# Filler matmuls on the tensor engine between expert groups, with waits for the PSUM bank they overwrite

A Trainium2 kernel in raw Bass, reviewed for correctness before it was run.

## The reference

~~~python
import math
import jax, jax.numpy as jnp
from jax import lax
import numpy as np
D_MODEL = 1024
BATCH = 1
SEQ = 512
DEPTH = 1
ATTN_HEADS = 8
ATTN_KV_HEADS = 2
HEAD_DIM = 64
ATTN_WIDTH = ATTN_HEADS * HEAD_DIM
WINDOW = 128
ATTN_BLOCK = 128
N_BUCKETS = 32
MAX_DISTANCE = 128
SSD_HEADS = 8
SSD_HEAD_DIM = 64
SSD_INNER = SSD_HEADS * SSD_HEAD_DIM
SSD_STATE = 128
SSD_GROUPS = 2
SSD_CONV = 4
SSD_CHUNK = 128
MIX_WIDTH = ATTN_WIDTH + SSD_INNER
PEER_HEADS = 8
N_KEYS = 128
N_EXPERTS = N_KEYS * N_KEYS
PEER_KEY_DIM = 256
PEER_HALF = PEER_KEY_DIM // 2
PEER_TOPK = 16
PEER_BLOCK = 128
EPS = 1e-6
KV_COLS = ATTN_KV_HEADS * HEAD_DIM
XBC_COLS = SSD_INNER + 2 * SSD_GROUPS * SSD_STATE
OFF_K = ATTN_WIDTH
OFF_V = OFF_K + KV_COLS
OFF_Z = OFF_V + KV_COLS
OFF_XBC = OFF_Z + SSD_INNER
OFF_DT = OFF_XBC + XBC_COLS
IN_COLS = OFF_DT + SSD_HEADS
kernel_name = 'hymba_swa_ssd_peer_block'
def rms_norm(x, w):
    xf = x.astype(jnp.float32)
    y = xf * lax.rsqrt(jnp.mean(xf * xf, axis=-1, keepdims=True) + EPS)
    return (y * w.astype(jnp.float32)).astype(x.dtype)
def t5_bucket(dist):
    n = jnp.maximum(dist, 0)
    max_exact = N_BUCKETS // 2
    nf = jnp.maximum(n, 1).astype(jnp.float32)
    large = max_exact + (jnp.log(nf / max_exact) / math.log(MAX_DISTANCE / max_exact)
                         * (N_BUCKETS - max_exact)).astype(jnp.int32)
    large = jnp.minimum(large, N_BUCKETS - 1)
    return jnp.where(n < max_exact, n, large)
def sliding_window_attention(q, k, v, sinks, rel_bias):
    b, s = q.shape[0], q.shape[1]
    nb = s // ATTN_BLOCK
    grp = ATTN_HEADS // ATTN_KV_HEADS
    qb = q.reshape(b, nb, ATTN_BLOCK, ATTN_KV_HEADS, grp, HEAD_DIM)
    def band(t):
        tp = jnp.pad(t, ((0, 0), (ATTN_BLOCK, 0), (0, 0), (0, 0)))
        tp = tp.reshape(b, nb + 1, ATTN_BLOCK, ATTN_KV_HEADS, HEAD_DIM)
        return jnp.concatenate([tp[:, :-1], tp[:, 1:]], axis=2)
    kb, vb = band(k), band(v)
    scores = jnp.einsum('bnqhgd,bnkhd->bnhgqk', qb, kb).astype(jnp.float32) * (HEAD_DIM ** -0.5)
    qi = jnp.arange(ATTN_BLOCK)[:, None]
    kj = jnp.arange(2 * ATTN_BLOCK)[None, :]
    dist = qi + ATTN_BLOCK - kj
    in_window = (dist >= 0) & (dist < WINDOW)
    key_pos = jnp.arange(nb)[:, None, None] * ATTN_BLOCK - ATTN_BLOCK + kj[None]
    valid = in_window[None] & (key_pos >= 0)
    bias = rel_bias[t5_bucket(dist)].astype(jnp.float32)
    bias = bias.transpose(2, 0, 1).reshape(ATTN_KV_HEADS, grp, ATTN_BLOCK, 2 * ATTN_BLOCK)
    scores = jnp.where(valid[None, :, None, None], scores + bias, -jnp.inf)
    sink = sinks.astype(jnp.float32).reshape(ATTN_KV_HEADS, grp)[:, :, None, None]
    m = jnp.maximum(jnp.max(scores, axis=-1, keepdims=True), sink)
    p = jnp.exp(scores - m)
    denom = jnp.sum(p, axis=-1, keepdims=True) + jnp.exp(sink - m)
    probs = (p / denom).astype(v.dtype)
    out = jnp.einsum('bnhgqk,bnkhd->bnqhgd', probs, vb)
    return out.reshape(b, s, ATTN_WIDTH)
def causal_depthwise_conv(x, w, bias):
    kw = w.shape[0]
    y = lax.conv_general_dilated(x, w[:, None, :], window_strides=(1,), padding=[(kw - 1, 0)],
                                 dimension_numbers=('NWC', 'WIO', 'NWC'),
                                 feature_group_count=x.shape[-1])
    return y + bias
def ssd_scan(x, dt, A, Bm, Cm):
    f32 = jnp.float32
    b, s, h, p = x.shape
    c = s // SSD_CHUNK
    L = SSD_CHUNK
    g = SSD_GROUPS
    r = h // g
    X = (x.astype(f32) * dt[..., None]).reshape(b, c, L, g, r, p)
    a = (dt * A).reshape(b, c, L, g, r).transpose(0, 3, 4, 1, 2)
    a_cum = jnp.cumsum(a, axis=-1)
    Bg = Bm.astype(f32).reshape(b, c, L, g, -1)
    Cg = Cm.astype(f32).reshape(b, c, L, g, -1)
    seg = a_cum[..., :, None] - a_cum[..., None, :]
    causal = jnp.tril(jnp.ones((L, L), dtype=bool))
    Lmat = jnp.where(causal, jnp.exp(jnp.where(causal, seg, 0.0)), 0.0)
    CB = jnp.einsum('bclgn,bcsgn->bgcls', Cg, Bg)
    y_diag = jnp.einsum('bgrcls,bcsgrp->bclgrp', CB[:, :, None] * Lmat, X)
    decay_to_end = jnp.exp(a_cum[..., -1:] - a_cum).transpose(0, 3, 4, 1, 2)
    states = jnp.einsum('bclgn,bclgrp->bcgrpn', Bg, X * decay_to_end[..., None])
    chunk_decay = jnp.exp(a_cum[..., -1]).transpose(3, 0, 1, 2)
    def step(h_prev, inp):
        st, dec = inp
        return h_prev * dec[..., None, None] + st, h_prev
    h0 = jnp.zeros((b, g, r, p, Bg.shape[-1]), f32)
    _, prev_states = lax.scan(step, h0, (states.transpose(1, 0, 2, 3, 4, 5), chunk_decay))
    decay_from_start = jnp.exp(a_cum).transpose(0, 3, 4, 1, 2)
    y_off = jnp.einsum('bclgn,cbgrpn->bclgrp', Cg, prev_states) * decay_from_start[..., None]
    return (y_diag + y_off).reshape(b, s, h, p)
def hybrid_mixer(xn, w_in, conv_w, conv_b, dt_bias, a_log, d_skip, ssd_norm_w, sinks, w_out, rel_bias):
    b, s, _ = xn.shape
    proj = xn @ w_in
    q = proj[..., :OFF_K].reshape(b, s, ATTN_HEADS, HEAD_DIM)
    k = proj[..., OFF_K:OFF_V].reshape(b, s, ATTN_KV_HEADS, HEAD_DIM)
    v = proj[..., OFF_V:OFF_Z].reshape(b, s, ATTN_KV_HEADS, HEAD_DIM)
    z = proj[..., OFF_Z:OFF_XBC]
    xbc = proj[..., OFF_XBC:OFF_DT]
    dt_raw = proj[..., OFF_DT:]
    attn_out = sliding_window_attention(q, k, v, sinks, rel_bias)
    xbc = jax.nn.silu(causal_depthwise_conv(xbc, conv_w, conv_b))
    xs = xbc[..., :SSD_INNER].reshape(b, s, SSD_HEADS, SSD_HEAD_DIM)
    Bm = xbc[..., SSD_INNER:SSD_INNER + SSD_GROUPS * SSD_STATE].reshape(b, s, SSD_GROUPS, SSD_STATE)
    Cm = xbc[..., SSD_INNER + SSD_GROUPS * SSD_STATE:].reshape(b, s, SSD_GROUPS, SSD_STATE)
    dt = jax.nn.softplus(dt_raw.astype(jnp.float32) + dt_bias.astype(jnp.float32))
    A = -jnp.exp(a_log.astype(jnp.float32))
    y = ssd_scan(xs, dt, A, Bm, Cm) + d_skip.astype(jnp.float32)[:, None] * xs.astype(jnp.float32)
    y = y.reshape(b, s, SSD_INNER) * jax.nn.silu(z.astype(jnp.float32))
    ssd_out = rms_norm(y, ssd_norm_w).astype(xn.dtype)
    return jnp.concatenate([attn_out, ssd_out], axis=-1) @ w_out
def peer(xn, w_query, sub_keys1, sub_keys2, expert_down, expert_up):
    f32 = jnp.float32
    b, s, d = xn.shape
    q = (xn @ w_query).reshape(b, s, PEER_HEADS, 2, PEER_HALF).astype(f32)
    s1 = jnp.einsum('bshk,nk->bshn', q[..., 0, :], sub_keys1.astype(f32))
    s2 = jnp.einsum('bshk,nk->bshn', q[..., 1, :], sub_keys2.astype(f32))
    v1, i1 = lax.top_k(s1, PEER_TOPK)
    v2, i2 = lax.top_k(s2, PEER_TOPK)
    cand = (v1[..., :, None] + v2[..., None, :]).reshape(b, s, PEER_HEADS, PEER_TOPK * PEER_TOPK)
    cand_idx = (i1[..., :, None] * N_KEYS + i2[..., None, :]).reshape(b, s, PEER_HEADS, PEER_TOPK * PEER_TOPK)
    top_s, pos = lax.top_k(cand, PEER_TOPK)
    idx = jnp.take_along_axis(cand_idx, pos, axis=-1)
    gates = jax.nn.softmax(top_s, axis=-1)
    nblk = s // PEER_BLOCK
    def to_blocks(t):
        return t.reshape((b, nblk, PEER_BLOCK) + t.shape[2:]).swapaxes(0, 1)
    def eval_block(args):
        xb, ib, gb = args
        u = expert_down[ib]
        pre = jnp.einsum('bthkd,btd->bthk', u, xb).astype(f32)
        act = (jax.nn.gelu(pre, approximate=False) * gb).astype(xb.dtype)
        return jnp.einsum('bthk,bthkd->btd', act, expert_up[ib])
    out = lax.map(eval_block, (to_blocks(xn), to_blocks(idx), to_blocks(gates)))
    return out.swapaxes(0, 1).reshape(b, s, d)
def setup_inputs(seed: int = 0) -> dict:
    key = jax.random.key(seed)
    ks = jax.random.split(key, 20)
    f32 = jnp.float32
    nrm = lambda k, shape, scale: (jax.random.normal(k, shape, f32) * scale)
    dt0 = jnp.exp(jax.random.uniform(ks[5], (DEPTH, SSD_HEADS), f32)
                  * (math.log(0.1) - math.log(0.001)) + math.log(0.001))
    return {
        'x': nrm(ks[0], (BATCH, SEQ, D_MODEL), 1.0),
        'norm_mix': 1.0 + nrm(ks[1], (DEPTH, D_MODEL), 0.05),
        'w_in': nrm(ks[2], (DEPTH, D_MODEL, IN_COLS), D_MODEL ** -0.5),
        'conv_w': nrm(ks[3], (DEPTH, SSD_CONV, XBC_COLS), SSD_CONV ** -0.5),
        'conv_b': nrm(ks[4], (DEPTH, XBC_COLS), 0.02),
        'dt_bias': dt0 + jnp.log(-jnp.expm1(-dt0)),
        'a_log': jnp.log(jax.random.uniform(ks[6], (DEPTH, SSD_HEADS), f32, 1.0, 16.0)),
        'd_skip': 1.0 + nrm(ks[7], (DEPTH, SSD_HEADS), 0.1),
        'ssd_norm_w': 1.0 + nrm(ks[8], (DEPTH, SSD_INNER), 0.05),
        'attn_sinks': nrm(ks[9], (DEPTH, ATTN_HEADS), 1.0),
        'w_out': nrm(ks[10], (DEPTH, MIX_WIDTH, D_MODEL), MIX_WIDTH ** -0.5),
        'rel_bias': nrm(ks[11], (N_BUCKETS, ATTN_HEADS), 0.5),
        'norm_ffn': 1.0 + nrm(ks[12], (DEPTH, D_MODEL), 0.05),
        'w_query': nrm(ks[13], (DEPTH, D_MODEL, PEER_HEADS * PEER_KEY_DIM), D_MODEL ** -0.5),
        'sub_keys1': nrm(ks[14], (DEPTH, N_KEYS, PEER_HALF), PEER_HALF ** -0.5),
        'sub_keys2': nrm(ks[15], (DEPTH, N_KEYS, PEER_HALF), PEER_HALF ** -0.5),
        'expert_down': nrm(ks[16], (DEPTH, N_EXPERTS, D_MODEL), D_MODEL ** -0.5),
        'expert_up': nrm(ks[17], (DEPTH, N_EXPERTS, D_MODEL), PEER_HEADS ** -0.5),
        'norm_final': 1.0 + nrm(ks[18], (D_MODEL,), 0.05),
    }
def reference(x, norm_mix, w_in, conv_w, conv_b, dt_bias, a_log, d_skip, ssd_norm_w, attn_sinks,
              w_out, rel_bias, norm_ffn, w_query, sub_keys1, sub_keys2, expert_down, expert_up,
              norm_final):
    h = x
    for l in range(DEPTH):
        h = h + hybrid_mixer(rms_norm(h, norm_mix[l]), w_in[l], conv_w[l], conv_b[l], dt_bias[l],
                             a_log[l], d_skip[l], ssd_norm_w[l], attn_sinks[l], w_out[l], rel_bias)
        h = h + peer(rms_norm(h, norm_ffn[l]), w_query[l], sub_keys1[l], sub_keys2[l],
                     expert_down[l], expert_up[l])
    return rms_norm(h, norm_final)
_drawn_inputs = setup_inputs
def setup_inputs(seed=0):
    import zlib
    import numpy as np
    out = dict(_drawn_inputs(seed))
    spreads = {}
    factors = {'attn_sinks': 3.907}
    for name, (base, spread) in spreads.items():
        noise = np.random.default_rng([zlib.crc32(name.encode()), seed]).standard_normal(out[name].shape)
        drawn = base * np.exp(spread * noise) if base else spread * noise
        out[name] = __import__('jax').numpy.asarray(drawn.astype(out[name].dtype))
    for name, factor in factors.items():
        out[name] = (out[name] * factor).astype(out[name].dtype)
    return out
~~~

## The kernel before

This version passed the check below.

Parts that the change does not touch are left out, as marked.

~~~python
import itertools
import math
from contextlib import ExitStack
import numpy as np
import concourse.bass as bass
from concourse import mybir
ALU = mybir.AluOpType
ACT = mybir.ActivationFunctionType
AX = mybir.AxisListType
F32 = mybir.dt.float32
I32 = mybir.dt.int32
U32 = mybir.dt.uint32
P = 128
D = 1024
KT = D // P
SEQ = 512
NT = SEQ // P
HEADS, KV_HEADS, HD = 8, 2, 64
WINDOW = 128
N_BUCKETS, MAX_DISTANCE = 32, 128
SH, SP, SN, SG = 8, 64, 128, 2
SR = SH // SG
CONV = 4
XBC = SH * SP + 2 * SG * SN
NXB = XBC // P
PH, NK, TOPK = 8, 128, 16
SLOTS = PH * TOPK
NS = 4 * SLOTS
NQ = 4 * PH
EPS = 1e-6
NEG = -1e30
LOWEST = -3.0e38
LW = 3 * P
RING = 5
VW = P + SH
S_VD = NXB
S_K = NXB + 1
S_Q = NXB + 2
STEPS = NXB + 6
NBLK = NXB + 9
HEAD_ORDER = (0, 1, 4, 5, 2, 3, 6, 7)
RING_E = 10
WIDER = 60
OUT_HEADS = 3
SHARE = 4
# ... lines 46 to 49 left out
LAST_IN_RING = [max((i for i in range(n) if ring_slot(i) == ring_slot(n)), default=None) for n in range(NBLK)]
LOADS_IN_RING = [1 + sum(ring_slot(i) == ring_slot(n) for i in range(n)) for n in range(NBLK)]
def by_dve(s):
    return s < OUT_HEADS * TOPK and s % SHARE == SHARE - 1
DVE_DONE = list(itertools.accumulate(int(by_dve(s)) for s in range(NS)))
PE_DONE = [s + 1 - DVE_DONE[s] for s in range(NS)]
ROW_OF = [s % RING_E if s < WIDER else (s - WIDER - 1) % (RING_E + 1) for s in range(NS)]
LAST_USER = [max((u for u in range(s - RING_E - 1, s) if u >= 0 and ROW_OF[u] == ROW_OF[s]), default=None) for s in range(NS)]
TIMES_USED = [sum(ROW_OF[u] == ROW_OF[s] for u in range(s + 1)) for s in range(NS)]
GROUPS = []
# ... lines 60 to 62 left out
N_BEFORE = {s0: i for i, (s0, _) in enumerate(itertools.chain(*GROUPS))}
GROUP_OF = [i for i, (_, _n) in enumerate(itertools.chain(*GROUPS)) for _ in range(_n)]
def layer(nc, x, x_t, w_in_blocks, w_vd, norm_mix, conv_w, conv_b, dt_bias, a_log, d_skip, ssd_norm_w, sinks, w_out,
          rel_bias, bucket_line, norm_ffn, w_query, keys1_t, keys2_t, experts_du, norm_cols, out):
    line_dram = nc.dram_tensor("line_scratch", (P, HEADS * LW), F32, kind="Internal").ap()
    with ExitStack() as ctx:
        def sb(name, shape, dt=F32):
            return ctx.enter_context(nc.sbuf_tensor(name, shape, dt))
        SEMS = {}
        def sem(name):
            if name not in SEMS:
                SEMS[name] = ctx.enter_context(nc.semaphore(name))
# ... lines 75 to 83 left out
        PAD = CONV - 1
# ... lines 85 to 164 left out
        ps = [ctx.enter_context(nc.psum_tensor(f"ps{i}", [P, 512], F32)) for i in range(8)]
        B_XS, B_BC, B_SEG, B_OFF, B_ACUM, B_ATT, B_SUM = 2, 3, (4, 5), 4, 5, (6, 7), 6
        MIX_BANKS = [(0, 1), (3, 3), (3, 3), (3, 3)]
        XT_BANKS = [(1, 1), (0, 2), (0, 2), (0, 2)]
# ... lines 169 to 180 left out
        acum_neg = sm[:, 0:4, :].rearrange("p i c -> p (i c)")
        def late_weight(q):
            t, r = divmod(q, PH)
            return (2 * t + (r == 6)) if t + 1 < NT and r in (3, 6) else None
# ... lines 185 to 195 left out
        LOADS = {}
        @block.sync
        def _(sp):
# ... lines 199 to 249 left out
            sp.wait_ge(sem("wo_half"), 4)
            sp.wait_ge(sem("row_free"), PE_DONE[TOPK - 1])
            for j in range(2):
                sp.dma_start(slot(14 + 3 * j), w_query[4][:, j * D:(j + 1) * D]
# ... lines 254 to 266 left out
        def _(gp):
# ... lines 268 to 296 left out
            def gather(s):
# ... lines 298 to 327 left out
                gp.indirect_dma_start(rows[b], None, experts_du, bass.IndirectOffsetOnAxis(
                    ap=idx[:, (q // PH) % 2, q % PH * TOPK + i:q % PH * TOPK + i + 1], axis=0)
                    ).then_inc(sem(f"row{b}"), 16)
            def gate_diagonal(s):
                q, i = divmod(s, TOPK)
                if i == 0:
                    gp.wait_ge(sem("gates_ready"), q - OUT_HEADS + 1)
                gp.wait_ge(sem("row_free"), PE_DONE[s - 8])
                g.tensor_scalar(diag(s), ident[:], eg[:, q % 2, i:i + 1], None, ALU.mult
                                ).then_inc(sem("gate_diag"), 1)
            skip(0)
# ... lines 339 to 370 left out
            for s in range(20, NS):
                gather(s)
                if s - 2 >= OUT_HEADS * TOPK:
                    gate_diagonal(s - 2)
            gate_diagonal(NS - 2)
            gate_diagonal(NS - 1)
        @block.scalar
        def _(act):
# ... lines 379 to 386 left out
            for t in range(NT):
                copy(r_diag[:, t, :], ident[:], "r_diag", scale=ss[:, 8 + t:9 + t])
            act.wait_ge(sem("r_ps"), 1)
            copy(r_all, ps[5][:], "r_all")
# ... lines 391 to 475 left out
            def transposed(t, b):
                act.wait_ge(sem("xn2T_ps"), 2 * t + b + 1)
                copy(xn2T[:, 4 * b:4 * b + 4, :], ps[XT_BANKS[t][b]][:].rearrange("p (k t) -> p k t", k=4), "xn2T_sb")
            def query(q):
                act.wait_ge(sem("q_ps"), q + 1)
# ... lines 481 to 490 left out
            def group(s0, n_slots):
# ... lines 492 to 495 left out
                if s0 == 0:
                    act.wait_ge(sem("off_ps"), NT - 1)
                if s0 == TOPK:
                    act.wait_ge(sem("gated"), 2)
                for s in range(s0, s0 + n_slots):
                    if by_dve(s):
                        continue
                    if s >= 8:
                        act.wait_ge(sem("row_free"), PE_DONE[s - 8])
                    nc.scalar.activation(diag(s), ident[:], ACT.Copy, scale=actv[:, s % 16:s % 16 + 1]
                                         ).then_inc(sem("diag"), 1)
            def late_diagonals(i, half):
# ... lines 508 to 515 left out
                for k in range(4 * half, 4 * half + 4):
                    nc.scalar.activation(w_late_k[:, k, :], ident[:], ACT.Copy, scale=late_cols[:, i % 2, k:k + 1]
                                         ).then_inc(sem("late_diag"), 1)
            def late_spread(i):
                for half in range(2):
                    act.wait_ge(sem("late_ps"), 2 * i + 2)
                    copy(w_late[:, 512 * half:512 * half + 512], ps[2 * half][:], "late_w")
            def late_group(s0, n_slots):
                part = slice(s0 % 16, s0 % 16 + n_slots)
# ... lines 525 to 527 left out
                for s in range(s0, s0 + n_slots):
                    act.wait_ge(sem("gate_diag"), s - OUT_HEADS * TOPK + 1)
                    nc.scalar.activation(diag(s), diag(s), ACT.Copy, scale=gel[:, s % 16:s % 16 + 1]
                                         ).then_inc(sem("diag"), 1)
# ... lines 532 to 623 left out
            group(44, 4)
            for q in range(OUT_HEADS, NQ):
                t, r = divmod(q, PH)
                for s0, n_slots in GROUPS[q]:
                    late_group(s0, n_slots)
                    done = s0 + n_slots - q * TOPK
                    if done == 4 and q + 1 < NQ:
                        exp_gates(q + 1)
                    if late_weight(q) is not None and done in (4, 8):
                        late_diagonals(late_weight(q), done // 4 - 1)
                    if late_weight(q) is not None and done == 12:
                        late_spread(late_weight(q))
                    if done == 8 and t and r == 0:
                        final_squares(t - 1)
                    if done == 8 and t + 1 < NT and r == 4:
                        squared(t + 1)
                    if done == 12:
                        if q + 2 < NQ:
                            query(q + 2)
                    if done == 16:
                        if q + 2 < NQ:
                            keyed(q + 2)
                        if t + 1 < NT and r == 5:
                            transposed(t + 1, 0)
                            transposed(t + 1, 1)
            final_squares(NT - 1)
        @block.vector
        def _(dve):
# ... lines 652 to 655 left out
            def rms(o, i, over, name):
                cols = o.shape[1]
                m, t = sq[:, 0:cols], sq[:, 4:4 + cols]
                go(v.tensor_scalar(m, i, over, EPS, ALU.mult, ALU.add))
                go(v.tensor_scalar(t.bitcast(I32), m.bitcast(I32), 1, None, ALU.logical_shift_right))
                go(v.tensor_scalar(o.bitcast(I32), t.bitcast(I32), -1.0, float(0x5f3759df), ALU.mult, ALU.add))
                if cols == 1:
                    go(v.tensor_scalar(m, m, -0.5, None, ALU.mult))
                for step in range(3):
                    last = name if step == 2 else "dve_step"
# ... lines 666 to 683 left out
            dve.wait_ge(sem("r_all"), 1)
            go(v.tensor_scalar(rz[:, 0, :], ss[:, 8:12], 0.5, None, ALU.mult), "rz_ready")
            go(v.scalar_tensor_tensor(rz[:, 1, :], rz[:, 0, :], 1.0 / 512, rz[:, 0, :], ALU.mult, ALU.mult))
            def z_product(t):
# ... lines 688 to 692 left out
            for j in range(NXB):
                projected(j, xraw[:, j, PAD:])
                if j == 0:
                    dve.wait_ge(sem("conv_in"), 32)
                    dve.wait_ge(sem("const"), LOADS["const"])
                go(v.tensor_scalar(xconv[:, :, j, :], by_chunk(xraw[:, j, 0:SEQ]), cw[:, 0, j:j + 1], None, ALU.mult))
                for k in range(1, CONV):
                    go(v.scalar_tensor_tensor(xconv[:, :, j, :], by_chunk(xraw[:, j, k:k + SEQ]), cw[:, k, j:j + 1], xconv[:, :, j, :],
# ... lines 701 to 703 left out
            def time_steps():
# ... lines 705 to 712 left out
                go(v.tensor_tensor(as4(u), as4(u), br(0), ALU.add))
                go(v.tensor_scalar(s, u, -1.0, None, ALU.mult))
                go(v.tensor_tensor(ab, u, s, ALU.max), "dt_abs")
                dve.wait_ge(sem("dt_exp"), 2)
                go(v.tensor_scalar(s, ex, 2.0, None, ALU.add))
                go(v.reciprocal(s2, s))
                go(v.tensor_tensor(s, ex, s2, ALU.mult))
                go(v.tensor_tensor(s2, s, s, ALU.mult))
                TERMS = 9
                go(v.memset(accum, 1.0 / (2 * TERMS - 1)))
                for k in range(TERMS - 2, -1, -1):
                    go(v.tensor_tensor(accum, accum, s2, ALU.mult))
                    go(v.tensor_scalar(accum, accum, 1.0 / (2 * k + 1), None, ALU.add))
                go(v.scalar_tensor_tensor(accum, accum, 2.0, s, ALU.mult, ALU.mult))
                go(v.scalar_tensor_tensor(dt, u, 0.0, accum, ALU.max, ALU.add))
                go(v.tensor_tensor(as4(a), as4(dt), br(1), ALU.mult))
                go(v.tensor_scalar(a, a, -1.0, None, ALU.mult), "a_ready")
                go(v.memset(a_pad, 0.0))
                for g in range(SG):
# ... lines 732 to 789 left out
            def scores(c, part):
                k0 = 0 if c else P
                if c and part == 0:
                    dve.wait_ge(sem("pv_ps"), c)
                if c == 0 and part == 0:
                    dve.wait_ge(sem("bias_in"), 16)
                dve.wait_ge(sem("score_ps"), 2 * c + part + 1)
# ... lines 797 to 801 left out
            def maxima(c):
# ... lines 803 to 805 left out
                go(v.tensor_tensor(sm[:, 7, :], hrow[:, 3, :], sm[:, 10, :], ALU.subtract))
                go(v.tensor_scalar(sm[:, 6, :], sm[:, 10, :], -1.0, None, ALU.mult), "neg_max")
            def attended(c):
                dve.wait_ge(sem("prob_exp"), 9 * c + 9)
# ... lines 810 to 856 left out
            def search_sums(q):
                go(v.tensor_tensor(sums.rearrange("p (a b) -> p a b", a=TOPK),
                                   pval[:, 0, :].unsqueeze(2).to_broadcast([P, TOPK, TOPK]),
                                   pval[:, 1, :].unsqueeze(1).to_broadcast([P, TOPK, TOPK]), ALU.add))
                go(v.max(tval[:, 0:8], sums))
                go(v.max_index(tpos[:, 0:8], tval[:, 0:8], sums))
                go(v.match_replace(sums, tval[:, 0:8], sums, LOWEST))
                go(v.max(tval[:, 8:16], sums))
                go(v.max_index(tpos[:, 8:16], tval[:, 8:16], sums))
                v.tensor_scalar(tdiff[:, q % 2], tval, tval[:, 0:1], None, ALU.subtract).then_inc(sem("found"), 1)
            def search_indices(q):
                v.tensor_scalar(digit[:, 0, :], tpos, 4, None, ALU.logical_shift_right).then_inc(sem("digit"), 1)
                v.tensor_scalar(digit[:, 1, :], tpos, 15, None, ALU.bitwise_and).then_inc(sem("digit"), 1)
                dve.wait_ge(sem("digit"), 2 * q + 2)
                go(v.tensor_copy(digf, digit))
                go(v.tensor_tensor(hit, digf.unsqueeze(3).to_broadcast([P, 2, TOPK, TOPK]),
                                   iota16.unsqueeze(1).unsqueeze(1).to_broadcast([P, 2, TOPK, TOPK]), ALU.is_equal))
                go(v.tensor_tensor(hit, hit, pidf.unsqueeze(2).to_broadcast([P, 2, TOPK, TOPK]), ALU.mult))
                go(v.tensor_reduce(part, hit, AX.X, ALU.add))
                go(v.scalar_tensor_tensor(idx[:, q // PH % 2, q % PH * TOPK:(q % PH + 1) * TOPK], part[:, 0, :],
                                          float(NK), part[:, 1, :], ALU.mult, ALU.add), "routed")
            def add_row(s):
# ... lines 879 to 884 left out
            def dots(s0, n_slots):
                for s in range(s0, s0 + n_slots):
                    dve.wait_ge(sem(f"row{ROW_OF[s]}"), 16 * TIMES_USED[s])
                    down = rows[ROW_OF[s]][:, 0:D]
                    v.tensor_tensor_reduce(down, down, xn2[s // SLOTS % 2], 1.0, 0.0, ALU.mult, ALU.add,
                                           pre[:, s % 16:s % 16 + 1]).then_inc(sem("dots"), 1)
                    if s == s0 and s and by_dve(s - 1):
                        add_row(s - 1)
            def gates(s0, n_slots):
                q = s0 // TOPK
                part = slice(s0 % 16, s0 % 16 + n_slots)
                if s0 % TOPK == 0:
                    dve.wait_ge(sem("gate_exp"), q + 1)
                    go(v.reciprocal(gsum[:, q % 2, 1:2], gsum[:, q % 2, 0:1]))
# ... lines 899 to 901 left out
            def scaled_gates(q):
                dve.wait_ge(sem("gate_exp"), q + 1)
                go(v.reciprocal(gsum[:, q % 2, 1:2], gsum[:, q % 2, 0:1]))
                v.tensor_scalar(eg[:, q % 2], eg[:, q % 2], gsum[:, q % 2, 1:2], None, ALU.mult
                                ).then_inc(sem("gates_ready"), 1)
            def finish(t):
                final = xn2[t % 2]
                if t + 1 < NT:
                    dve.wait_ge(sem("late_w"), 4 * t + 4)
                dve.wait_ge(sem("fin_sq"), 2 * t + 2)
                if t == NT - 1:
# ... lines 913 to 1025 left out
            add_projection(3, 0)
            for q in range(OUT_HEADS, NQ):
                t, r = divmod(q, PH)
                for s0, n_slots in GROUPS[q]:
                    dots(s0, n_slots)
                    done = s0 + n_slots - q * TOPK
                    if q == OUT_HEADS and done == 4:
                        add_projection(NT - 1, 1)
                    if done == 4 and q + 1 < NQ:
                        search_sums(q + 1)
                    if done == 8 and q + 1 < NQ:
                        search_indices(q + 1)
                        scaled_gates(q + 1)
                    if done == 12 and r == 0 and t:
                        finish(t - 1)
                    if done == 16 and q + 2 < NQ:
                        search_halves(q + 2)
                    if done == 12:
                        if r == 4 and t + 1 < NT:
                            dve.wait_ge(sem("late_w"), 4 * t + 2)
                            norm_ffn_tile(t + 1, w_late)
            finish(NT - 1)
        @block.tensor
        def _(pe):
            mm = nc.tensor.matmul
            pe.wait_ge(sem("const"), LOADS["const"])
            def project_tile(t):
                for k in range(KT):
                    if k % 4 == 0:
                        pe.wait_ge(sem("xT_sb"), 2 * t + k // 4 + 1)
                        if t == 0 and k:
                            pe.wait_ge(sem("ring0"), 16)
                    last = mm(ps[0][:, t * P:(t + 1) * P], ring[:, 0, k, :], xnT[:, t, k, :],
                              start=(k == 0), stop=(k == KT - 1))
                return last
            def project(n_step):
# ... lines 1062 to 1068 left out
                for k in range(KT):
                    last = mm(bank[:].rearrange("p (t c) -> p t c", t=NT), ring[:, ring_slot(b), k, :], xnT[:, :, k, :], start=(k == 0), stop=(k == KT - 1))
                last.then_inc(sem("step_ps"), 1)
            def project_z(t):
# ... lines 1073 to 1080 left out
                for i in range(4):
                    for k in range(KT):
                        last = mm(ps[z_bank(t)][:, i * P:(i + 1) * P], xnT[:, t, k, :],
                                  ring[:, ring_slot(NXB + 5 + i), k, :], start=(k == 0), stop=(k == KT - 1))
                last.then_inc(sem("z_ps"), 1)
            def project_values():
                pe.wait_ge(sem("wvd_in"), 16)
                for t in range(NT):
                    for k in range(KT):
                        last = mm(ps[6 + t // 2][:, t % 2 * VW:(t % 2 + 1) * VW], xnT[:, t, k, :],
                                  w_vd_sb[:, k, :], start=(k == 0), stop=(k == KT - 1))
                last.then_inc(sem("step_ps"), 1)
            a = dtv[:, 7, :]
            def ssd_start(c):
# ... lines 1095 to 1100 left out
                for j in range(4):
                    nc.tensor.transpose(ps[B_XS][:, j * P:(j + 1) * P], xconv[:, c, j, :], ident[:])
                for g in range(SG if c < NT - 1 else 0):
                    nc.tensor.transpose(ps[B_BC][:, g * P:(g + 1) * P], xconv[:, c, 4 + g, :], ident[:])
                for g in range(SG):
                    last = mm(ps[B_BC][:, (2 + g) * P:(3 + g) * P], xconv[:, c, 4 + g, :], xconv[:, c, 6 + g, :],
                              start=True, stop=True)
                last.then_inc(sem("nat_ps"), 1)
            def ssd_segments(c):
# ... lines 1110 to 1116 left out
                for r in range(SR):
                    for g in range(SG):
                        rows_g = slice(64 * g, 64 * g + 32)
                        pick = 64 * g + c * SR + r
                        ins = mm(ps[B_SEG[g]][:, r * P:(r + 1) * P], ident[rows_g, pick:pick + 1].to_broadcast([32, P]),
                                 acum_rows[rows_g, :], start=True, stop=True)
                        if r == SR - 1:
                            ins.then_inc(sem("seg_ps"), 1)
            def decay_sums():
                pe.wait_ge(sem("a_ready"), 1)
                mm(ps[B_ACUM][:, 0:32], tri[:], a, start=True, stop=True)
                mm(ps[B_ACUM][:, 32:64], ones[:], a, start=True, stop=True).then_inc(sem("acum_ps"), 1)
                pe.wait_ge(sem("a_padded"), SG)
                mm(ps[4][:, 0:P], a_pad, tri[:], start=True, stop=True).then_inc(sem("acum_rows_ps"), 1)
            def ssd_off(c):
                tc = slice(c * P, (c + 1) * P)
                pe.wait_ge(sem("seg_sb"), SG * c + 1)
                pe.wait_ge(sem("state_ready"), c)
                for g in range(SG):
                    last = mm(ps[B_OFF][:, g * 256:(g + 1) * 256], xconv[:, c, 6 + g, :], state[:, g * 256:(g + 1) * 256],
                              start=True, stop=True)
                last.then_inc(sem("off_ps"), 1)
            def ssd_state(c):
                pe.wait_ge(sem("nat_sb"), 2 * c + 2)
                pe.wait_ge(sem("xend"), c + 1)
                for g in range(SG):
                    last = mm(ps[B_BC][:, g * 256:(g + 1) * 256], bnat[:, g * P:(g + 1) * P],
                              xend[:, g * 256:(g + 1) * 256], start=True, stop=True)
                last.then_inc(sem("state_ps"), 1)
            def ssd_diagonal(c):
                pe.wait_ge(sem("lm_ready"), SG * (c + 1))
                for hh in range(SH):
                    last = mm(ps[B_XS][:, hh * SP:(hh + 1) * SP], decay[:, hh // SR, (hh % SR) * P:(hh % SR + 1) * P],
                              xdt[:, hh * SP:(hh + 1) * SP], start=True, stop=True)
                last.then_inc(sem("y_ps"), 1)
            def scores(c, part):
# ... lines 1153 to 1162 left out
                for j in range(2):
                    for kv in range(KV_HEADS):
                        half = slice(HD * kv, HD * kv + HD)
                        last = mm(ps[B_ATT[kv]][:, j * 256 + k0:j * 256 + 256], qkT[half, 1 + 2 * part + j, tc],
                                  qkT[half, 0, c * P - P + k0:(c + 1) * P], start=True, stop=True)
                last.then_inc(sem("score_ps"), 1)
            def turn_probs(c, b):
# ... lines 1170 to 1172 left out
                for hh in (2 * b, 2 * b + 1):
                    for kb in range(0 if c else 1, 2):
                        i = (hh % 2) * 2 + kb
                        last = nc.tensor.transpose(ps[B_ATT[b % 2]][:, i * P:(i + 1) * P],
                                                   prob[:, hh, kb * P:(kb + 1) * P], ident[:])
                last.then_inc(sem("pt_ps"), 1)
            def attend(c):
                pe.wait_ge(sem("pt_sb"), 4 * c + 3)
                for hh in range(HEADS):
# ... lines 1182 to 1184 left out
                    for kb in range(0 if c else 1, 2):
                        i = (hh % 2) * 2 + kb
                        last = mm(ps[B_SUM][:, hh * HD:(hh + 1) * HD], probT[:, hh // 2, i * P:(i + 1) * P],
                                  v_sb[:, c - 1 + kb, kv * HD:(kv + 1) * HD], start=(kb == 0 or c == 0),
                                  stop=(kb == 1))
                last.then_inc(sem("pv_ps"), 1)
            def turn_mix(c, part):
                pe.wait_ge(sem(("mixA_ready", "mixS_ready")[part]), c + 1)
                if c == 0 and part == 0:
                    pe.wait_ge(sem("proj_out"), NXB + 5)
                elif c == 0:
                    pe.wait_ge(sem("z_taken"), 1)
                elif c == 1 and part:
                    pe.wait_ge(sem("cb_ready"), NT)
                else:
                    pe.wait_ge(sem("mixT_sb"), 2 * c + 1 - part)
                for k in range(4):
                    last = nc.tensor.transpose(ps[MIX_BANKS[c][part]][:, k * P:(k + 1) * P],
                                               (mix_a, mix_s)[part][:, k * P:(k + 1) * P], ident[:])
                last.then_inc(sem(("mixA_ps", "mixS_ps")[part]), 1)
            def out_piece(c, b, k):
                if k == 0:
                    pe.wait_ge(sem("mixT_sb"), 2 * c + 2)
                    if c == 0:
                        pe.wait_ge(sem("wo_in"), 16)
                    elif c == 1 and b == 0:
                        pe.wait_ge(sem("z_taken"), NT)
                    elif c == 1:
                        pe.wait_ge(sem("diag_read"), NT)
                    else:
                        pe.wait_ge(sem("h_mixed"), 2 * c + b - 1)
                ins = mm(ps[out_bank(c, b)][:], mixT[c][:, k, :], wo[:, k, b * 512:(b + 1) * 512], start=(k == 0),
                         stop=(k == KT - 1), skip_group_check=True)
                if k == KT - 1:
                    ins.then_inc(sem("wo_half"), 1)
# ... lines 1220 to 1222 left out
            def transpose_normed(t, part):
# ... lines 1224 to 1227 left out
                elif t == 0:
                    pe.wait_ge(sem("xn2T_sb"), 1)
                for k in range(4 * part, 4 * part + 4):
                    last = nc.tensor.transpose(ps[XT_BANKS[t][part]][:, k % 4 * P:(k % 4 + 1) * P],
                                               xn2[t % 2][:, k * P:(k + 1) * P], ident[:])
                last.then_inc(sem("xn2T_ps"), 1)
            def query(q):
                if q < PH:
                    pe.wait_ge(sem(f"wq_in{q}"), 32 if q == 4 else 16)
                if q % PH == 0:
                    pe.wait_ge(sem("xn2T_sb"), 2 * (q // PH) + 2)
                if q in (1, 2):
                    pe.wait_ge(sem("s_sb"), q)
                elif q == 3:
                    pe.wait_ge(sem("mixT_sb"), 2 * NT)
                elif q > 3:
                    pe.wait_ge(sem("s_sb"), q - 1)
                w = w_head[q % PH]
                for j in range(2):
                    for k in range(KT):
                        last = mm(ps[query_bank(q)][:, j * P:(j + 1) * P], w[:, k, j, :], xn2T[:, k, :],
                                  start=(k == 0), stop=(k == KT - 1))
                last.then_inc(sem("q_ps"), 1)
            def keyed(q):
                pe.wait_ge(sem("q_sb"), q + 1)
                if q == 0:
                    pe.wait_ge(sem("keys_in"), 32)
                for j in range(2):
                    last = mm(ps[query_bank(q)][:, 256 + j * P:256 + (j + 1) * P], qT[:, q % 2, j, :], keysT[:, j, :],
                              start=True, stop=True)
                last.then_inc(sem("s_ps"), 1)
            def expert(s):
                t = s // SLOTS
                pe.wait_ge(sem("diag"), PE_DONE[s])
                if s % SLOTS == 0:
                    if t == 0:
                        pe.wait_ge(sem("off_read"), NT - 1)
                        pe.wait_ge(sem("seg_sb"), SG * NT)
                    elif t == 1:
                        pe.wait_ge(sem("mixT_sb"), 2 * NT)
                    else:
                        pe.wait_ge(sem("final_ready"), 2 * (t - 1))
                up = rows[ROW_OF[s]][:, D:2 * D]
                for b in range(2):
                    last = mm(acc(t, b)[:], diag(s), up[:, b * 512:(b + 1) * 512],
                              start=(s % SLOTS == 0), stop=False, skip_group_check=True)
                    if b == 0 and s % SLOTS == SLOTS - 1:
                        last.then_inc(sem("acc_half"), 1)
                last.then_inc(sem("row_free"), 1)
            def experts(s0, n_slots):
                for s in range(s0, s0 + n_slots):
                    if not by_dve(s):
                        expert(s)
            def pieces(first, end):
                for i in range(first, end):
                    out_piece(1 + i // TOPK, i % TOPK // KT, i % KT)
            def late_weights(i):
                pe.wait_ge(sem("late_diag"), KT * (i + 1))
                if i == 0:
                    pe.wait_ge(sem("h_mixed"), 2 * NT)
                elif i % 2:
                    pe.wait_ge(sem("xn2T_sb"), 2 * (i // 2 + 2))
                else:
                    pe.wait_ge(sem("late_w"), 2 * i)
                for half in range(2):
                    mm(ps[2 * half][:].rearrange("p (k c) -> p k c", k=4), ones[:], w_late_k[:, 4 * half:4 * half + 4, :],
                       start=True, stop=True).then_inc(sem("late_ps"), 1)
            def add_residual(t):
                pe.wait_ge(sem("h_mixed"), 2 * t + 2)
                if t == 0:
                    pe.wait_ge(sem("row_added"), DVE_DONE[-1])
                for b in range(2):
                    mm(acc(t, b)[:], ident[:], h[:, t, b * 512:(b + 1) * 512], start=False, stop=False,
                       skip_group_check=True)
            pe.wait_ge(sem("first_in"), 16)
            project_tile(0)
            project_tile(1)
            project_tile(2)
            project_tile(3).then_inc(sem("step_ps"), 1)
            project(1)
            project(2)
            pe.wait_ge(sem("r_diag"), NT)
            mm(ps[5][:], ones[:], r_diag.rearrange("p t c -> p (t c)"), start=True, stop=True).then_inc(sem("r_ps"), 1)
            pe.wait_ge(sem("line_in"), 32)
            pe.wait_ge(sem("rb_ones"), 1)
            mm(ps[4][0:HEADS, 0:LW], rb[:], buckets, start=True, stop=True).then_inc(sem("line_ps"), 1)
            for n_step in range(3, NXB):
                project(n_step)
            project_values()
            project(S_K)
            project(S_Q)
            project(S_Q + 1)
            decay_sums()
            ssd_start(0)
            project(S_Q + 2)
            ssd_state(0)
            ssd_segments(0)
            project(S_Q + 3)
            ssd_diagonal(0)
            scores(0, 0)
            ssd_segments(1)
            ssd_start(1)
            scores(0, 1)
            ssd_off(1)
            project_z(0)
            ssd_state(1)
            turn_probs(0, 0)
            turn_probs(0, 1)
            ssd_diagonal(1)
            ssd_segments(2)
            turn_probs(0, 2)
            ssd_start(2)
            turn_probs(0, 3)
# ... lines 1341 to 1382 left out
            turn_probs(3, 1)
            pieces(0, 1)
            turn_probs(3, 2)
            pieces(1, 2)
            turn_mix(2, 0)
            turn_probs(3, 3)
            attend(3)
            turn_mix(3, 1)
            experts(0, 1)
            keyed(2)
            experts(1, 1)
            turn_mix(3, 0)
            experts(2, 2)
            pieces(2, 4)
            pieces(4, 8)
            experts(4, 4)
            query(3)
            experts(8, 4)
            pieces(8, 12)
            experts(12, 4)
            experts(16, 4)
            experts(20, 4)
            pieces(16, 20)
            pieces(12, 16)
            pieces(20, 24)
            keyed(3)
            experts(24, 4)
            experts(28, 4)
            query(4)
            experts(32, 4)
            keyed(4)
            pieces(24, 28)
            pieces(28, 32)
            experts(36, 4)
            pieces(32, 36)
            experts(40, 4)
            pieces(36, 40)
            experts(44, 4)
            pieces(40, 44)
            pieces(44, 48)
            for q in range(OUT_HEADS, NQ):
                t, r = divmod(q, PH)
                for s0, n_slots in GROUPS[q]:
                    experts(s0, n_slots)
                    done = s0 + n_slots - q * TOPK
                    if done == 12 and late_weight(q) is not None:
                        late_weights(late_weight(q))
                    if done == 8 and r == PH - 1 - t // (NT - 1):
                        add_residual(t)
                    if done == 8 and q + 2 < NQ:
                        query(q + 2)
                    if done == 12 and q + 2 < NQ:
                        keyed(q + 2)
                    if done == 12 and r == 5 and t + 1 < NT:
                        transpose_normed(t + 1, 0)
                        transpose_normed(t + 1, 1)
def bucket_lines():
    dist = P + P - 1 - np.arange(LW)
    n = np.maximum(dist, 0)
    exact = N_BUCKETS // 2
    nf = np.maximum(n, 1).astype(np.float32)
    large = exact + (np.log(nf / np.float32(exact)) / np.float32(math.log(MAX_DISTANCE / exact))
                     * np.float32(N_BUCKETS - exact)).astype(np.int32)
    large = np.minimum(large, N_BUCKETS - 1)
    which = np.where(n < exact, n, large)
    ok = (dist >= 0) & (dist < WINDOW)
    lines = np.zeros((N_BUCKETS + 1, LW), np.float32)
    lines[which[ok], np.nonzero(ok)[0]] = 1.0
    lines[N_BUCKETS, ~ok] = NEG
    return lines
def kernel(**inputs):
    import numpy as _np
    import concourse.bacc as _bacc
    from concourse import mybir as _mybir
    from concourse.bass_utils import run_bass_kernel_spmd as _run
    g = {k: _np.asarray(a) for k, a in inputs.items()}
    w = g["w_in"][0]
    kv = HEADS * HD
    off_v, off_z = kv + KV_HEADS * HD, kv + 2 * KV_HEADS * HD
    off_x = off_z + SH * SP
    off_dt = off_x + XBC
    cols = [_np.arange(off_x + j * P, off_x + (j + 1) * P) for j in range(NXB)]
    cols += [_np.arange(kv, off_v)]
    cols += [_np.concatenate([_np.arange(j * HD, (j + 1) * HD), _np.arange((4 + j) * HD, (5 + j) * HD)]) for j in range(4)]
    cols += [_np.arange(off_z + j * P, off_z + (j + 1) * P) for j in range(4)]
    v_dt = _np.concatenate([_np.arange(off_v, off_z), _np.arange(off_dt, off_dt + SH)])
    out_rows = _np.concatenate([_np.arange(j * HD, (j + 1) * HD) for j in HEAD_ORDER] + [_np.arange(HEADS * HD, D)])
    def by_rows(m):
        return _np.ascontiguousarray(m.reshape(KT, P, m.shape[1]).transpose(1, 0, 2).reshape(P, -1))
    host = {
        "x": g["x"], "x_t": g["x"][0].reshape(NT, P, KT, P).transpose(0, 3, 2, 1).reshape(NT, P, KT * P), "w_in_blocks": _np.stack([by_rows(w[:, c]) for c in cols]), "w_vd": by_rows(w[:, v_dt]),
# ... lines 1474 to 1477 left out
        "w_out": g["w_out"][0][out_rows], "rel_bias": g["rel_bias"][:, HEAD_ORDER], "bucket_line": bucket_lines(), "norm_ffn": g["norm_ffn"],
        "w_query": g["w_query"][0].reshape(KT, P, PH, 2, P).transpose(2, 1, 3, 0, 4).reshape(PH, P, 2 * D),
        "keys1_t": g["sub_keys1"][0].T, "keys2_t": g["sub_keys2"][0].T,
        "experts_du": _np.concatenate([g["expert_down"][0], g["expert_up"][0]], axis=1),
# ... lines 1482 to 1485 left out
    for name, a in host.items():
        a = _np.ascontiguousarray(a)
        arrays[f"in_{name}_dram"] = a
        args.append(nc.dram_tensor(f"in_{name}_dram", a.shape, _mybir.dt.from_np(a.dtype), kind="ExternalInput").ap())
    out = nc.dram_tensor("out_0_dram", (1, SEQ, D), F32, kind="ExternalOutput").ap()
# ... lines 1491 to 1494 left out
~~~

## The change

The tensor engine's clock falls back to half rate when the engine sits idle, and the expert loop leaves gaps while it waits for gathered rows and diagonals. The change adds `filler`, eight 128x128 identity matmuls issued in the main loop when `done` is 4 or `TOPK` and `q + 2 < NQ`, to keep the array busy. Their result is never read. They go to `ps[2]`, and `filler` first waits until the scalar engine has drained that bank's late-weight spreads and transposes.

~~~diff
--- before.py
+++ after.py
@@ -1291,8 +1291,16 @@
                     pe.wait_ge(sem("late_w"), 2 * i)
                 for half in range(2):
                     mm(ps[2 * half][:].rearrange("p (k c) -> p k c", k=4), ones[:], w_late_k[:, 4 * half:4 * half + 4, :],
                        start=True, stop=True).then_inc(sem("late_ps"), 1)
+            def filler(q, done):
+                past = q + 1 if done == TOPK else q
+                n_late = sum(late_weight(i) is not None for i in range(past))
+                if n_late:
+                    pe.wait_ge(sem("late_w"), 2 * n_late)
+                pe.wait_ge(sem("xn2T_sb"), 2 + 2 * sum(i % PH == 5 and i // PH + 1 < NT for i in range(past)))
+                for i in range(8):
+                    mm(ps[2][:, 0:P], ident[:], ident[:], start=True, stop=True)
             def add_residual(t):
                 pe.wait_ge(sem("h_mixed"), 2 * t + 2)
                 if t == 0:
                     pe.wait_ge(sem("row_added"), DVE_DONE[-1])
@@ -1424,8 +1432,10 @@
                 t, r = divmod(q, PH)
                 for s0, n_slots in GROUPS[q]:
                     experts(s0, n_slots)
                     done = s0 + n_slots - q * TOPK
+                    if done in (4, TOPK) and q + 2 < NQ:
+                        filler(q, done)
                     if done == 12 and late_weight(q) is not None:
                         late_weights(late_weight(q))
                     if done == 8 and r == PH - 1 - t // (NT - 1):
                         add_residual(t)
~~~

## The check

The check is the build for the chip, then a run in the instruction-level simulator with its race detector on. The run must end, and the outputs must be finite and agree with the reference within bounds. The ways it can end:

A. it passes
B. a data race: two accesses to the same memory (SBUF, PSUM or DRAM) that nothing orders, a PSUM bank conflict among them
C. a semaphore race: a wait that different increments can meet, or an increment or clear that is not ordered with a wait and can change what the wait sees
D. deadlock or hang: instructions wait on each other for ever, whether the build finds the cycle, the simulator stops, or the run times out
E. NaN or inf turns up in an output or on the way
F. wrong values: finite, but they differ from the reference by more than the check allows
G. a read of memory that was never written or still holds another tile's data, or an access out of bounds
H. the build refuses the kernel: no space, an operand or instruction that the hardware rules do not allow, or a check of the builder such as low-precision accumulation
I. the chip stops the program with an error

## The review, before the run

The new work writes columns 0 to 127 of `ps[2]` and reads `ident`. `ident` comes in with the constants and PE has already waited for them. Shapes, dtype and bank size are legal. Nothing reads the result, so numerics only matter if live data is overwritten. The question is who else owns bank 2 at each call.

**Users of bank 2**
- SSD: `B_XS` is 2, with its reads counted by `diag_read`.
- Output projection: `out_piece(1, 1, ·)` waits for `diag_read` at `NT`, so that half sits in bank 2. For later tiles, `h_mixed >= 2 * c + b - 1` is the wait for reusing the previous tile's bank of the same `b`. So `out_piece(3, 1, ·)`, pieces 40 to 47, is in bank 2 too. `out_bank` itself is not shown. `late_weights(0)` agrees: it writes `ps[0]` and `ps[2]` and first waits for `h_mixed` at `2 * NT`.
- `late_weights`, drained by ACT and counted by `late_w`.
- `XT_BANKS[t][1]` for t >= 1, drained by ACT and counted by `xn2T_sb`.
- The query waits point to banks 1 and 3, and the `expert` waits to 4 to 7. No clash there.

**Late weights: safe**
- Each spread raises `late_w` by 2.
- At q=3, done=16, `past` is 4, `n_late` is 1 and the wait is 2. PE issued `late_weights(0)` at done=12.
- At q=6, done=4, the wait is 2; at done=16 it is 4. Tiles 1 and 2 repeat the pattern.

**Transposes: safe**
- At q=5, done=16, the wait is `xn2T_sb >= 4`. PE issued both transposes at done=12, and ACT copies them after its own last group. That group needs nothing PE has yet to do, so there is no cycle.
- At q=5, done=4, the wait is 2, and the new transposes follow later in PE's own order.

**Semaphores and accumulation: safe**
- `filler` adds no increments, and each semaphore it waits on only grows through ACT.
- `start=True` clears written-bits in bank 2 only. The projection group there closed at piece 47.

**Least trusted: q=3, done=4**
- `past` is 3 and no i in 0..2 has a late weight. `n_late` is 0 and `if n_late:` skips that wait.
- The other wait is `xn2T_sb >= 2`, met since tile 0's transposes.
- The last owner of bank 2 at this point is the output projection of tile 3, half 1, finished by `pieces(44, 48)` just before the loop.
- Its reader is DVE. In the first iteration, DVE runs the dots of slots 48 to 51 and only then `if q == OUT_HEADS and done == 4: add_projection(NT - 1, 1)`.
- PE reaches the filler after the experts of slots 48 to 51, which wait for `diag`. ACT raises `diag` from dots 48 to 51 and the gate diagonals. All of that depends on DVE work before `add_projection(NT - 1, 1)`.
- So PE's write and DVE's read of bank 2 are unordered. The eighth `h_mixed` would order them, but PE first waits for it in `late_weights(0)` at done=12, eight slots later.
- The filler needed `pe.wait_ge(sem("h_mixed"), 2 * NT)` when `n_late` is zero.

In likely timing DVE starts its read directly after the dots, while ACT still needs the gelu and diagonals and PE the experts that use them. The values may therefore come out right. On hardware, the Trainium skill's PSUM page says overlapping access by two engines to one bank and quadrant raises a collision error. A detector that follows semaphores must report the pair whatever the timing.

Chances: A 9%, B 85%, C 1%, D 1%, E 0.5%, F 2%, G 0.5%, H 0.5%, I 0.5%.

Forecast: B

## The result

The version failed with a data race.

~~~text
PsumBankConflict: PSUM bank conflict (core 0): DVE READ(ps2) and the earlier PE WRITE(ps2) both use PSUM bank 2, partitions 0-31, and nothing orders them: the earlier instruction is PE instruction #819 and engine DVE is only synchronized with PE instructions through #809. Two engines may not access one 2048-byte PSUM bank within the same 32-partition quadrant at the same time, reads included and whether or not their bytes overlap (here partitions 0-127 on PE and 0-127 on DVE): the bank is one single-ported RAM per partition and the hardware does not arbitrate. On trn2 the NEFF runs to completion and NRT reports TRAINIUM_NC_ERROR_TYPE_PSUM_COLLISION (NRT_EXEC_COMPLETED_WITH_ERR, code 1004), a colliding read can return corrupted data and a colliding Activation or DVE write is mostly dropped; measured for every pairing of a PE write, an Activation read or write and a DVE read or write in one block, clean across quadrants and across banks. Order the two with a semaphore wait, or put them on different banks. (neuron-cc's scheduler fences such pairs, in a pass concourse does not run; Tile serializes the accesses to each PSUM bank.)
Prior Instruction I-10395 :  PE Matmult out=[dt.float32@ps2_set:[[512, 128], [1, 128]]] in=[dt.float32@ident_set:[[128, 128], [1, 128]], dt.float32@ident_set:[[128, 128], [1, 128]]] start_tensor_calc=True stop_tensor_calc=True tile_size=(128, 128) tile_position=(0, 0) 
Current Instruction I-6812 : DVE TensorTensor wait:S[wo_half]>=8 out=[dt.float32@h_set+3584:[[4096, 128], [1, 512]]] in=[dt.float32@h_set+3584:[[4096, 128], [1, 512]], dt.float32@ps2_set:[[512, 128], [1, 512]]] op=AluOpType.add  update:S[h_mixed]++1
~~~

## The repair

A later version passed the same check. Against the failing version:

~~~diff
--- before.py
+++ after.py
@@ -1287,18 +1287,19 @@
                     pe.wait_ge(sem("h_mixed"), 2 * NT)
                 elif i % 2:
                     pe.wait_ge(sem("xn2T_sb"), 2 * (i // 2 + 2))
                 else:
                     pe.wait_ge(sem("late_w"), 2 * i)
                 for half in range(2):
                     mm(ps[2 * half][:].rearrange("p (k c) -> p k c", k=4), ones[:], w_late_k[:, 4 * half:4 * half + 4, :],
                        start=True, stop=True).then_inc(sem("late_ps"), 1)
             def filler(q, done):
+                pe.wait_ge(sem("h_mixed"), 2 * NT)
                 past = q + 1 if done == TOPK else q
                 n_late = sum(late_weight(i) is not None for i in range(past))
                 if n_late:
                     pe.wait_ge(sem("late_w"), 2 * n_late)
                 pe.wait_ge(sem("xn2T_sb"), 2 + 2 * sum(i % PH == 5 and i // PH + 1 < NT for i in range(past)))
                 for i in range(8):
                     mm(ps[2][:, 0:P], ident[:], ident[:], start=True, stop=True)
             def add_residual(t):
                 pe.wait_ge(sem("h_mixed"), 2 * t + 2)
@@ -1427,19 +1428,19 @@
             pieces(36, 40)
             experts(44, 4)
             pieces(40, 44)
             pieces(44, 48)
             for q in range(OUT_HEADS, NQ):
                 t, r = divmod(q, PH)
                 for s0, n_slots in GROUPS[q]:
                     experts(s0, n_slots)
                     done = s0 + n_slots - q * TOPK
-                    if done in (4, TOPK) and q + 2 < NQ:
+                    if done in (4, TOPK) and OUT_HEADS < q < NQ - 2:
                         filler(q, done)
                     if done == 12 and late_weight(q) is not None:
                         late_weights(late_weight(q))
                     if done == 8 and r == PH - 1 - t // (NT - 1):
                         add_residual(t)
                     if done == 8 and q + 2 < NQ:
                         query(q + 2)
                     if done == 12 and q + 2 < NQ:
                         keyed(q + 2)
~~~

## Which parts matter

Each of these was run through the same check:

- only the part of the repair at lines 1296 to 1296 (from `past = q + 1 if done == TOPK else q`) of the failing version: passed the check
- only the part of the repair at lines 1436 to 1436 (from `if done in (4, TOPK) and q + 2 < NQ:`) of the failing version: passed the check

## Why

`filler` overwrites `ps[2]` on its first call, while the vector engine may still have to read a result from that bank. The value at risk is the output projection of tile 3, second half.

**The last owner of the bank**
- `pieces(44, 48)`, just before the loop, ends with i = 47. That gives c = 1 + 47 // 16 = 3, b = 15 // 8 = 1 and k = 7.
- Its last matmul raises `wo_half` to 8.
- The reader in the message waits for `S[wo_half]>=8`, reads 512 columns of `ps2_set` and writes `h_set+3584`. With 1024 columns per tile, 3584 = 3 * 1024 + 512, which is tile 3, half 1. It updates `S[h_mixed]`.
- In DVE's code this is `add_projection(NT - 1, 1)` at q = 3, done = 4, placed after the dots of slots 48 to 51.

**The writer**
- The first call is `filler(3, 4)`. `past` is 3, and `late_weight` is None for 0, 1 and 2, so `n_late` is 0 and the `late_w` wait is skipped.
- No i in 0..2 has `i % PH == 5`, so the other wait is `xn2T_sb` at 2, which tile 0's transposes already satisfy.
- Neither wait mentions the projection's reader.

**What does order the two engines**
- Before the filler, PE runs the experts of slots 48 to 51. They wait for `diag`, which ACT raises after the dots.
- So the filler comes after dot 51. DVE's read also comes after dot 51, and nothing orders the two.
- In the other direction, the read's `wo_half` wait covers PE only through the projection, ahead of those experts and the filler. The tool puts it as "only synchronized with PE instructions through #809", with the conflicting matmul at #819.
- The matmul covers columns 0 to 127 and the read columns 0 to 511. The bytes themselves overlap, not only the bank.

**Why later calls are safe**

At q = 3, done = 12, PE enters `late_weights(0)`, which waits for `h_mixed` at `2 * NT`. Every later filler follows that wait in PE's program order. From then on the `late_w` and `xn2T_sb` counts cover the other users of bank 2.

**The repair**

It has two parts, and each passed the check alone.
- `pe.wait_ge(sem("h_mixed"), 2 * NT)` in `filler` makes the write wait for all eight projection reads. It cannot deadlock at q = 3. The dots of slots 48 to 51 are done by then, and the matmul that raises `wo_half` to 8 is ahead of the filler in PE's order.
- `OUT_HEADS < q < NQ - 2` drops both fillers of q = 3. The first remaining one, at q = 4, comes after `late_weights(0)` and its wait. The upper bound equals the old `q + 2 < NQ`; only the lower bound is new.

Both cure the race. The first adds the missing edge, and the second removes the only call that lacked it. With the second in place, the first is already satisfied whenever it is reached.

**Not settled**

The runs do not show whether an output would have been wrong. The message calls the PE write "earlier". If that is also the order in time, 128 columns of the projection were replaced before DVE added them. The run stopped at the race, and no comparison of values is shown. No timing shows whether the filler speeds the kernel up.

## On a chip

Yes, it could do harm. The tool message and the PSUM page of the Trainium skill say that two engines overlapping on one bank and quadrant raise a collision error (status 1004) and can corrupt the read. The code adds a second harm: a filler that finishes before the read, with no overlap, leaves identity values in 128 columns that DVE then adds to `h`, while a run in which DVE finishes its read before the filler writes would not be harmed by it.

## The review in hindsight

The review named the fault and the letter. What decided it was evaluating `filler`'s computed waits for the very first call: `n_late` is 0 at q = 3, done = 4, so `if n_late:` leaves only a wait that is already met. It then asked who had used bank 2 last and found DVE's read placed after the dots that feed PE's experts.

The bank was inferred, because `out_bank` is left out above. The waits on `diag_read` and `h_mixed`, the one in `late_weights(0)` included, pointed to bank 2, and the message confirms `ps2` for tile 3, half 1.

One remark was weaker than it read. The review said that in likely timing DVE reads first and "The values may therefore come out right". The message names the PE write as the earlier access, so the run gives that estimate no support. The forecast did not depend on it.

## What to carry to other kernels

When a change adds a write to a shared PSUM bank, list every earlier owner of the bank and find the waits that cover its last access on each other engine. A wait whose count is computed from past loop trips should be evaluated at the first call, where the count may be zero and the owner may be code from before the loop. A semaphore chain through a third engine orders the new write after the reading engine's instruction that started the chain, not after what that engine does next.
